# A change to a kernel

A Trainium2 kernel in raw Bass. Each change is traced through the code before it is run; then its result is given, and at the end why.

## The inputs

From the reference program:

~~~python
D_MODEL = 1024
BATCH = 1
SEQ = 512
DEPTH = 1
CHUNK = 64
EPS = 1e-6
NEG = -1e30
SWA_HEADS = 8
SWA_KV_HEADS = 2
SWA_HEAD_DIM = 64
SWA_WINDOW = 128
SWA_WINDOW_CHUNKS = SWA_WINDOW // CHUNK
MLA_HEADS = 8
MLA_Q_RANK = 256
MLA_KV_RANK = 128
MLA_NOPE_DIM = 64
MLA_ROPE_DIM = 32
MLA_V_DIM = 64
MLA_Q_BLOCK = 128
ROPE_THETA = 10000.0
SWA_Q_COLS = SWA_HEADS * SWA_HEAD_DIM
SWA_KV_COLS = SWA_KV_HEADS * SWA_HEAD_DIM
IN_COLS = SWA_Q_COLS + 2 * SWA_KV_COLS + MLA_Q_RANK + MLA_KV_RANK + MLA_ROPE_DIM
D_MIX = SWA_HEADS * SWA_HEAD_DIM + MLA_HEADS * MLA_V_DIM
PEER_HEADS = 8
PEER_N_KEYS = 128
PEER_N_EXPERTS = PEER_N_KEYS * PEER_N_KEYS
PEER_KEY_DIM = 128
PEER_TOPK = 16
PEER_TOKEN_BLOCK = 128
kernel_name = "hybrid_swa_mla_peer_adaln_block"
_drawn_inputs = setup_inputs
def setup_inputs(seed: int = 0) -> dict:
    key = jax.random.key(seed)
    ks = jax.random.split(key, 24)
    f32 = jnp.float32
    L = DEPTH
    def nrm(k, shape, scale):
        return jax.random.normal(k, shape, f32) * scale
    def gain(k, shape):
        return 1.0 + 0.05 * jax.random.normal(k, shape, f32)
    x = jax.random.normal(ks[0], (BATCH, SEQ, D_MODEL), f32)
    c = jax.random.normal(ks[1], (BATCH, D_MODEL), f32)
    positions = (jnp.arange(SEQ, dtype=jnp.int32)[None, :]
                 + jax.random.randint(ks[2], (BATCH, 1), 0, 1024, dtype=jnp.int32))
    return {
        'x': x,
        'c': c,
        'positions': positions,
        'w_ada': nrm(ks[3], (L, D_MODEL, 6 * D_MODEL), 0.5 * D_MODEL ** -0.5),
        'b_ada': nrm(ks[4], (L, 6 * D_MODEL), 0.02),
        'norm1_g': gain(ks[5], (L, D_MODEL)),
        'norm2_g': gain(ks[6], (L, D_MODEL)),
        'w_in': nrm(ks[7], (L, D_MODEL, IN_COLS), D_MODEL ** -0.5),
        'swa_q_norm': gain(ks[8], (L, SWA_HEAD_DIM)),
        'swa_k_norm': gain(ks[9], (L, SWA_HEAD_DIM)),
        'swa_sinks': nrm(ks[10], (L, SWA_HEADS), 1.0),
        'mla_q_a_norm': gain(ks[11], (L, MLA_Q_RANK)),
        'mla_kv_a_norm': gain(ks[12], (L, MLA_KV_RANK)),
        'mla_w_uq': nrm(ks[13], (L, MLA_Q_RANK, MLA_HEADS * (MLA_NOPE_DIM + MLA_ROPE_DIM)), MLA_Q_RANK ** -0.5),
        'mla_w_ukv': nrm(ks[14], (L, MLA_KV_RANK, MLA_HEADS * (MLA_NOPE_DIM + MLA_V_DIM)), MLA_KV_RANK ** -0.5),
        'mla_q_norm': gain(ks[15], (L, MLA_NOPE_DIM + MLA_ROPE_DIM)),
        'mla_k_norm': gain(ks[16], (L, MLA_NOPE_DIM + MLA_ROPE_DIM)),
        'w_out': nrm(ks[17], (L, D_MIX, D_MODEL), D_MIX ** -0.5),
        'peer_w_query': nrm(ks[18], (L, D_MODEL, PEER_HEADS * PEER_KEY_DIM), D_MODEL ** -0.5),
        'peer_sub_keys': nrm(ks[19], (L, PEER_HEADS, 2, PEER_N_KEYS, PEER_KEY_DIM // 2), (PEER_KEY_DIM // 2) ** -0.5),
        'peer_u': nrm(ks[20], (L, PEER_N_EXPERTS, D_MODEL), D_MODEL ** -0.5),
        'peer_v': nrm(ks[21], (L, PEER_N_EXPERTS, D_MODEL), PEER_HEADS ** -0.5),
    }
def setup_inputs(seed=0):
    import zlib
    import numpy as np
    out = dict(_drawn_inputs(seed))
    spreads = {}
    factors = {'norm1_g': 4.591,
     'swa_q_norm': 6.842,
     'swa_k_norm': 7.026,
     'mla_q_a_norm': 8.0,
     'mla_kv_a_norm': 4.289,
     'mla_q_norm': 8.0,
     'mla_k_norm': 8.0,
     'norm2_g': 5.47}
    for name, (base, spread) in spreads.items():
        noise = np.random.default_rng([zlib.crc32(name.encode()), seed]).standard_normal(out[name].shape)
        drawn = base * np.exp(spread * noise) if base else spread * noise
        out[name] = __import__('jax').numpy.asarray(drawn.astype(out[name].dtype))
    for name, factor in factors.items():
        out[name] = (out[name] * factor).astype(out[name].dtype)
    return out
~~~

## The kernel

This version passes the check below. Parts that the changes do not touch are left out, as marked.

~~~python
import concourse.bass as bass
from concourse import mybir
from concourse.alu_op_type import AluOpType as ALU
from contextlib import ExitStack
F32 = mybir.dt.float32
F32R = mybir.dt.float32r
I32 = mybir.dt.int32
U32 = mybir.dt.uint32
ACT = mybir.ActivationFunctionType
X = mybir.AxisListType.X
P = 128
D = 1024
T = 512
KD = D // P
TT = T // P
EPS = 1e-6
NEG = -1e30
SH, SKV, SD = 8, 2, 64
SG = SH // SKV
# ... lines 20 to 23 left out
Z_K = SH * SD
Z_V = Z_K + SKV * SD
# ... lines 26 to 29 left out
PH, NK, KTOP, PD = 8, 128, 16, 64
NT = NK
# ... lines 32 to 37 left out
XR = P // XT
TD = ND * P - XT
SLOTS = PH * KTOP
SU = SLOTS + SLOTS // XR
# ... lines 42 to 48 left out
def slope(h):
    return 2.0 ** (-8.0 * (h + 1) / SH)
def build(nc, xT, c, positions, position_cols, w_ada, b_ada, norm1_g, norm2_g, w_in, swa_q_norm, swa_k_norm,
# ... lines 52 to 54 left out
    with ctx:
        def sem(name):
            return ctx.enter_context(nc.semaphore(name))
        BASE = 16512
# ... lines 59 to 76 left out
        (oT,), _ = region(at1, [("oT", [P, KD, T], F32)])
        (m_late,), _ = region(at0, [("m_late", [P, 2, 2 * MH, QK], F32)])
        (wlo0, whi0, wlo2), _ = region(at0, [("wlo0", [P, KD, CH], F32R), ("whi0", [P, KD, CH], F32R), ("wlo2", [P, KD, CH], F32R)])
        (oTlo,), _ = region(at1, [("oTlo", [P, KD, T], F32R)])
# ... lines 81 to 94 left out
        qTs, kcT = qkc[:, 0, :, :], qkc[:, 1, :, :]
# ... lines 96 to 111 left out
        (qpT,), _ = region(at1, [("qpT", [P, PH, T], F32)])
        (h2hi, h2lo), at3 = region(at2, [("h2hi", [P, KD, T], F32R), ("h2lo", [P, KD, T], F32R)])
        (y_more,), _ = region(at2, [("y_more", [P, D], F32)])
        (h2T,), at_h = region(at3, [("h2T", [P, KD, T], F32)])
        (skT, rstd2), at_h = region(at_h, [("skT", [P, PH, NK], F32), ("rstd2", [P, T], F32)])
        (whi1,), _ = region(at_h, [("whi1", [P, KD, CH], F32R)])
        (oThi,), _ = region(at2, [("oThi", [P, KD, T], F32R)])
        (sout0, sout1), at_h = region(at_h, [("sout0", [P, 2 * PH, NK], F32), ("sout1", [P, 2 * PH, NK], F32)])
        (sout2,), _ = region(at0, [("sout2", [P, 2 * PH, NK], F32)])
# ... lines 121 to 132 left out
        (wS, E, Ef, E2, wg, aa, cc, spread), at_t = region(at_t, [
            ("wS", [P, P], F32), ("E", [P, SLOTS], U32), ("Ef", [P, SLOTS], F32), ("E2", [P, SU - SLOTS], U32),
            ("wg", [P, SU], F32), ("aa", [P, SU], F32), ("cc", [P, SU], F32), ("spread", [P, XT], F32)])
        at_c = max(at_t, at_a)
        at4 = at_c
        raw, at4 = region(at4, [(f"raw{b}", [P, D], F32) for b in range(3)])
        hi, at4 = region(at4, [(f"hi{b}", [P, D], F32R) for b in range(3)])
        lo, at4 = region(at4, [(f"lo{b}", [P, D], F32R) for b in range(3)])
        act_out, at4 = region(at4, [(f"act_out{b}", [P, TD], F32) for b in range(2)])
        rows, at4 = region(at4, [(f"rows{b}", [P, D], F32) for b in range(3)])
        row_res, _ = region(BASE, [(f"row_res{b}", [P, D], F32) for b in range(4)])
        x_part = rows[0]
        rows = [t[:] for t in rows + row_res]
# ... lines 146 to 152 left out
        (y_tok,), at5 = region(at5, [("y_tok", [P, D], F32)])
        assert at5 <= at_t - 2 * SLOTS * 4 - 4 * (3 * SU + 2 * XT)
        ps = ctx.enter_context(nc.psum_tensor("ps", [P, 8, 512], F32))
        ada_ps = ps[:, 7, 0:6 * KD]
        abf = ps[:, 1, 0:2 * SLOTS].rearrange("p (a h k) -> p a h k", a=2, h=PH)
# ... lines 158 to 160 left out
        more = nc.dram_tensor("more", (2, XT, SLOTS), F32).ap()
# ... lines 162 to 192 left out
        zq_sb = sem("zq_sb")
# ... lines 194 to 208 left out
        biased = sem("biased")
# ... lines 210 to 255 left out
        spread_ready = sem("spread_ready")
        row_in = [sem(f"row_in{b}") for b in range(NROWS)]
        row_used = sem("row_used")
        aa_gelu = sem("aa_gelu")
        cc_ready = sem("cc_ready")
# ... lines 261 to 267 stand in the diff
        a_out = [sem(f"a_out{b}") for b in range(2)]
        gate_in = [sem(f"gate_in{b}") for b in range(2)]
        act_back = [sem(f"act_back{b}") for b in range(4)]
        c_mul = sem("c_mul")
        c_hi = sem("c_hi")
# ... lines 273 to 279 left out
        weights_of = {"ada": w_ada, "in": w_in, "out": w_out, "query": peer_w_query}
# ... lines 281 to 288 left out
        ada_order = [j for kind, _, j, _ in chunks if kind == "ada"]
# ... lines 290 to 296 left out
            return ps[0:1, 4 + direct.index(j), :]
        def ada_rows(j):
            at = T * (1 + direct.index(j))
            return pb[:].rearrange("p a j k -> p (a j k)")[0:1, at:at + CH]
        def chunk(n):
# ... lines 302 to 310 stand in the diff
            if kind == "s":
                return [b] if b == 0 else [b - 1, b]
            return list(range(b + 1))
        def p_view(u, kind):
            if kind == "s":
                return pb[:, u % 4, :, :]
            return pb[:, u % 4, :, :].rearrange("p j k -> p (j k)")[:, 0:512].unsqueeze(1)
        def pt_slots(kind, b):
            if kind == "s":
                return [(2 * j + kb - (b - 1), j, (kb - (b - 1)) * P, kb) for j in range(2) for kb in key_tiles(kind, b)]
            return [(kb, 0, kb * P, kb) for kb in key_tiles(kind, b)]
# ... lines 322 to 324 left out
            return q % 6 if q < 2 * TT else 6
        build_at = {p: S0 + (p - 1) * (SEARCH + BUILD) + SEARCH for p in range(1, TT)}
        search_at = {p: build_at[p] - SEARCH for p in range(1, TT)}
        search_at[0] = 0
# ... lines 329 to 335 stand in the diff
        for p in range(1, TT):
# ... lines 337 to 351 stand in the diff
            return (p - 1) * 2 * BUILD + 2 * i + half
        NGROUPS = 2 * sum(steps_of.values())
        def dense(of, k):
            return of[:, k, 0:TD]
        def gathered(of):
            return of[:, :, ND * P:T]
        def gathered_more(of):
            return of[:, :, TD:ND * P].unsqueeze(3).to_broadcast([P, KD, XT, XR])
        block = ctx.enter_context(nc.Block())
        @block.sync
        def _(sp):
            def load_chunk(n):
                at, before = slot[n]
                if before:
                    sp.wait_ge(chunk_used[at], before)
                _, w, j, cols = chunks[n]
                sp.dma_start(chunk(n)[:, :, 0:cols],
                             w[:, j * CH:j * CH + cols].rearrange("(k p) n -> p k n", p=P)).then_inc(chunk_in[at], 16)
            sp.dma_start(cT[:], c).then_inc(c_in, 16)
            sp.dma_start(res[:], xT).then_inc(x_in, 16)
# ... lines 372 to 375 left out
            sp.wait_ge(mt_ps, 4 * TT)
            load_chunk(place["out", 1])
            sp.wait_ge(o_sb, NU)
            for n in range(place["ada", 6], place["ada", 10]):
                load_chunk(n)
            sp.wait_ge(mix_ps, KD)
# ... lines 382 to 388 stand in the diff
                sp.dma_start(raw[m % 3][:], src).then_inc(t_in[m % 3], 16)
            load_chunk(place["ada", 10])
            for m in range(2):
                load_tile(m)
            load_chunk(place["ada", 11])
            load_tile(2)
            sp.wait_ge(x1_ready, KD)
            sp.dma_start(x1, res[:]).then_inc(x1_out, 16)
            for p in range(1, TT):
                sp.wait_ge(s_copied, p + 1)
                sp.dma_start(keys[p], sout[p][:].rearrange("p a n -> p (a n)")).then_inc(s_out[p % 2], 16)
            def send_gates(p, part):
                sp.wait_ge(g_sb, p * 2 * BUILD + 2)
                part_ = slice(part * (NT // GP), (part + 1) * (NT // GP))
                sp.dma_start(gates[p - 1, :, part_, :], stage[:, part_, :]).then_inc(g_out, 16)
            def load_weights(n):
                if n >= 4:
                    sp.wait_ge(c_mul, n - 3)
                if n % GB == 0:
                    b = n // GB
                    sp.dma_start(gate[b % 2][:], gates[:, :, n:n + GB, :].rearrange("a p i t -> p a i t")).then_inc(gate_in[b % 2], 16)
                sp.wait_ge(a_out[n % 2], 16 * (n // 2 + 2))
                sp.dma_start(act_in[n % 4][:], gelus[n]).then_inc(act_back[n % 4], 16)
# ... lines 412 to 418 stand in the diff
                for p in range(2, TT):
                    if 0 <= m - 4 - search_at[p] < GP:
                        send_gates(p - 1, m - 4 - search_at[p])
                if m == build_at[TT - 1] + 6:
                    sp.wait_ge(more_ready, 1)
                    sp.dma_start(more[0], Ef[P - XT:P, :]).then_inc(more_out, 16)
                    sp.dma_start(more[1], IJW[P - XT:P, 2, :, :].rearrange("p h k -> p (h k)")).then_inc(more_out, 16)
                if m == build_at[TT - 1] + 8:
                    sp.wait_ge(more_out, 32)
                    sp.dma_start(E2[:].bitcast(F32), more[0].rearrange("t (r k) -> (t r) k", r=XR)).then_inc(more_in, 16)
                    sp.dma_start(wg[:, SLOTS:SU], more[1].rearrange("t (r k) -> (t r) k", r=XR)).then_inc(more_in, 16)
                if m == tail_at + 4:
                    sp.wait_ge(oh_used, NGROUPS + 2)
                    sp.wait_ge(g_out, 16 * GP * (ND - 1))
# ... lines 433 to 439 left out
            sp.wait_ge(row_used, 2 * SU)
            sp.dma_start(res[:], x1).then_inc(x1_in, 16)
            for d in range(KD):
                sp.wait_ge(y_sb, d + 1)
                sp.dma_start(outT[d], res[:, d, :]).then_inc(out_done, 16)
            sp.wait_ge(out_done, 16 * KD)
        @block.gpsimd
        def _(pool):
# ... lines 448 to 462 left out
            for tt in range(TT):
# ... lines 464 to 467 left out
                nc.gpsimd.tensor_copy(mk[:, :, NOPE:QK],
                                      z[:, tt, Z_KR:Z_KR + ROPE].unsqueeze(1).to_broadcast([P, MH, ROPE])).then_inc(m_built, 1)
            sum_squares(rstd2[:], h2T, sq2, sq2_sum, KD - 1)
            def low_u(m):
                pool.wait_ge(t_hi, m + 1)
                nc.gpsimd.tensor_tensor(lo[m % 3][:], raw[m % 3][:], hi[m % 3][:].bitcast(F32), ALU.subtract).then_inc(u_lo, 1)
            def gather(g):
# ... lines 475 to 478 left out
                if g >= NROWS:
                    pool.wait_ge(row_used, g - NROWS + 1)
                if g == SLOTS:
                    pool.wait_ge(more_in, 32)
                table, slot_ = (u_rows, g) if g < SU else (v_rows, g - SU)
                at = E[:, slot_:slot_ + 1] if slot_ < SLOTS else E2[:, slot_ - SLOTS:slot_ - SLOTS + 1]
                nc.gpsimd.indirect_dma_start(rows[g % NROWS], None, table,
# ... lines 486 to 493 stand in the diff
                    g += 1
            while g < 2 * SU:
                gather(g)
                g += 1
        @block.scalar
        def _(act):
            steps = [0]
            def settled(ins):
                steps[0] += 1
                ins.then_inc(act_step, 1)
                act.wait_ge(act_step, steps[0])
# ... lines 505 to 513 left out
            act.dma_start(g_swa[:, SH, :], swa_k_norm.partition_broadcast(P)).then_inc(small_in, 16)
# ... lines 515 to 517 left out
            act.dma_start(sinks[:], swa_sinks.partition_broadcast(P)).then_inc(small_in, 16)
# ... lines 519 to 526 left out
            nc.scalar.activation(rstd1, ps[:, 6, :], ACT.Sqrt, bias=eps[:], scale=1.0 / D).then_inc(sd1, 1)
# ... lines 528 to 536 left out
            def copy_z(n, tt):
                q = z_order.index(n) * TT + tt
                cols = chunks[place["in", n]][3]
                act.wait_ge(z_ps, q + 1)
                dst, src = z[:, tt, n * CH:n * CH + cols], ps[:, z_bank(q), 0:cols]
                if n == 0:
                    dst = dst.rearrange("p (g v d) -> p v g d", v=SKV, g=SG)
                    src = src.rearrange("p (v g d) -> p v g d", v=SKV, g=SG)
# ... lines 545 to 550 left out
            for tt in range(TT):
# ... lines 552 to 554 left out
                nc.scalar.activation(zsq_k[:, tt, :], z[:, tt, Z_K:Z_V], ACT.Square).then_inc(z_stat, 1)
# ... lines 556 to 563 left out
            nc.scalar.activation(rz[:, :, SH:12], rz[:, :, SH:12], ACT.Sqrt).then_inc(z_sd, 1)
            copy_z(0, 0)
            square_queries(0)
            for tt in range(TT):
                act.wait_ge(zt_ps, tt + 1)
                nc.scalar.activation(kcT[:, :, tt * P:(tt + 1) * P], ps[:, tt, :].rearrange("p (g t) -> p g t", g=4),
# ... lines 570 to 589 left out
            def copy_queries(tt):
                act.wait_ge(zq_ps, tt + 1)
                nc.scalar.activation(qTs[:, :, tt * P:(tt + 1) * P], ps[:, tt, :].rearrange("p (g t) -> p g t", g=SG),
                                     ACT.Copy).then_inc(zq_sb, 1)
            def root_queries(tt):
                act.wait_ge(z_var, 2 + tt)
                nc.scalar.activation(rz[:, tt, 0:SH], rz[:, tt, 0:SH], ACT.Sqrt).then_inc(z_sd, 1)
# ... lines 597 to 627 left out
            def exponentials(u):
                kind, b, _, _ = units[u]
                act.wait_ge(biased, u + 1)
                nk = len(key_tiles(kind, b)) * P
                for j in range(heads_of(kind)):
                    if kind == "s":
                        src = pb[:, u % 4, j, 256 - nk:257]
# ... lines 635 to 641 left out
            def copy_pt(u):
                kind, b, _, _ = units[u]
# ... lines 644 to 646 left out
                slots_ = slice(0, 4) if kind == "s" and b > 0 else slice(1, 4, 2) if kind == "s" else slice(0, b + 1)
# ... lines 648 to 651 left out
            for u in range(NU):
# ... lines 653 to 664 left out
                if 24 <= u < 24 + KD // 2:
                    nc.scalar.activation(oThi[:, u - 24, :], oT[:, u - 24, :], ACT.Copy).then_inc(o_hi, 1)
# ... lines 667 to 671 left out
            for k in range(KD // 2, KD):
                nc.scalar.activation(oThi[:, k, :], oT[:, k, :], ACT.Copy).then_inc(o_hi, 1)
# ... lines 674 to 681 left out
            nc.scalar.activation(rstd2[:], ps[:, 5, :], ACT.Sqrt, bias=eps[:], scale=1.0 / D).then_inc(sd2, 1)
# ... lines 683 to 688 left out
            nc.scalar.activation(spent[:, 2:3], eps[:], ACT.Gelu)
# ... lines 690 to 692 left out
            def high(m):
# ... lines 694 to 698 left out
                nc.scalar.activation(hi[m % 3][:], raw[m % 3][:], ACT.Copy).then_inc(t_hi, 1)
# ... lines 700 to 714 left out
            def gelu(n):
                act.wait_ge(a_ps, n + 1)
                act.wait_ge(a_out[n % 2], 16 * (n // 2 + 1))
                nc.scalar.activation(act_out[n % 2][:], ps[:, DOT_BANKS[n % 2], 0:TD], ACT.Gelu).then_inc(gelu_done, 1)
                act.wait_ge(gelu_done, n + 3)
                act.dma_start(gelus[n], act_out[n % 2][:]).then_inc(a_out[n % 2], 16)
            def weigh_one_hot(p, i, half):
                q = group(p, i, half)
# ... lines 723 to 725 left out
                for t in range(HB):
                    col = (2 * i + half) * HB + t
                    last = nc.scalar.activation(ohW[half][:, t, :], eqI[:, half, t, :], ACT.Copy, scale=wS[:, col:col + 1])
                last.then_inc(ohw_ready, 1)
            def copy_gates(p, i, half):
                q, col = group(p, i, half), (2 * i + half) * HB
                act.wait_ge(oh_used, q + 3)
                nc.scalar.activation(stage[:, :, col:col + HB],
                                     ps[:, 2 + half, :].rearrange("p (t i) -> p i t", t=HB), ACT.Copy).then_inc(g_sb, 1)
# ... lines 735 to 743 left out
            for n in range(NT):
                if n >= 1:
                    high(n + 2)
                if n in building:
                    p, i = building[n]
                    for half in range(2):
                        weigh_one_hot(p, i, half)
                    gelu(n)
                    if i == 0 and p == 1:
                        act.wait_ge(s_out[1], 32)
                    if i == 0 and p >= 2:
                        act.wait_ge(g_out, 16 * GP * (p - 1))
# ... lines 756 to 770 stand in the diff
                if n + 3 < NT:
                    high_c(n + 3)
        @block.tensor
        def _(pe):
            def arrived(n):
# ... lines 776 to 810 left out
            def z_tile(n, tt):
# ... lines 812 to 819 left out
                cols = chunks[at][3]
                for k in range(KD):
                    if q == 0:
                        pe.wait_ge(h_ready, k + 1)
                    last = nc.tensor.matmul(ps[:, z_bank(q), 0:cols], hT[:, k, tt * P:(tt + 1) * P],
                                            chunk(at)[:, k, 0:cols], start=(k == 0), stop=(k == KD - 1))
# ... lines 826 to 836 left out
            for tt in range(TT):
                pe.wait_ge(zn_ready, tt + 1)
                for f, c0 in enumerate((Z_K, Z_CQ, Z_CQ + P, Z_CKV)):
                    last = nc.tensor.transpose(ps[:, tt, f * P:(f + 1) * P], z[:, tt, c0:c0 + P], ident[:])
                last.then_inc(zt_ps, 1)
            def turn_queries(tt):
# ... lines 843 to 845 left out
                for g in range(SG):
# ... lines 847 to 850 left out
            def project(tt):
                cols = slice(tt * P, (tt + 1) * P)
                if tt >= 1:
                    pe.wait_ge(up_sb, 2 * tt - 1)
                for bank, c0, n in ((0, 0, 512), (1, 512, 256)):
                    for k in range(2):
                        last = nc.tensor.matmul(ps[:, bank, 0:n], kcT[:, 1 + k, cols], wuq[:, k, c0:c0 + n],
# ... lines 858 to 861 left out
                for bank, c0 in ((2, 0), (3, 512)):
                    last = nc.tensor.matmul(ps[:, bank, :], kcT[:, 3, cols], wukv[:, c0:c0 + 512], start=True, stop=True)
# ... lines 864 to 877 left out
            turn_heads(0)
            project(3)
            turn_heads(1)
            z_tile(0, 3)
# ... lines 882 to 898 stand in the diff
                                            start=True, stop=True)
                last.then_inc(s_done, 1)
            def transposes(u):
                kind, b, _, _ = units[u]
# ... lines 903 to 905 left out
                for slot, j, c0, _ in pt_slots(kind, b):
                    last = nc.tensor.transpose(ps[:, 4 + u % 2, slot * P:(slot + 1) * P],
                                               p_view(u, kind)[:, j, c0:c0 + P], ident[:])
                last.then_inc(pt_ps, 1)
            def values(u):
                kind, b, sub, j0 = units[u]
                pe.wait_ge(pt_sb, u + 1)
                if u >= 2:
                    pe.wait_ge(o_sb, u - 1)
                tiles = key_tiles(kind, b)
# ... lines 916 to 922 stand in the diff
                    last = nc.tensor.matmul(ps[64 * half:64 * half + 64, 3 * (u % 2) + 3, 0:P], v, pt[:, u % 2, slot, :],
                                            start=(kb == tiles[0]), stop=(kb == tiles[-1]))
                last.then_inc(o_ps, 1)
            for tt in range(3):
# ... lines 927 to 933 left out
            pe.wait_ge(zq_sb, TT)
# ... lines 935 to 995 left out
            def key_scores(tt):
                for h in range(PH):
                    if tt == 0:
                        pe.wait_ge(qp_sb, h + 1)
                    for half in range(2):
                        rows_ = slice(PD * half, PD * (half + 1))
                        last = nc.tensor.matmul(ps[:, 4 * (1 - tt % 2) + 2 * half + h // 4, (h % 4) * P:(h % 4 + 1) * P],
# ... lines 1003 to 1011 left out
            def turn_tokens(part, done):
# ... lines 1013 to 1015 left out
                else:
                    pe.wait_ge(row_used, SLOTS)
                for k in range(KD):
                    cols = slice(k * P, (k + 1) * P)
# ... lines 1020 to 1026 stand in the diff
                    cols = slice(k * P, (k + 1) * P)
                    nc.tensor.matmul(out, hi[n % 3][:, cols], dense(h2hi, k), start=(k == 0), stop=False)
                    nc.tensor.matmul(out, hi[n % 3][:, cols], dense(h2lo, k), start=False, stop=False)
                    last = nc.tensor.matmul(out, lo[n % 3][:, cols], dense(h2hi, k), start=False, stop=(k == KD - 1))
                last.then_inc(a_ps, 1)
            def token_gates(p, i, half):
                q = group(p, i, half)
# ... lines 1034 to 1036 left out
                for t in range(HB):
                    last = nc.tensor.matmul(ps[:, 2 + half, t * P:(t + 1) * P], ohJ[half][:, t, :], ohW[half][:, t, :],
# ... lines 1039 to 1045 left out
            for n in range(NT):
                if n in building:
# ... lines 1048 to 1051 left out
                    for half in range(2):
                        token_gates(p, i, half)
                else:
                    if n == 4:
                        turn_tokens(x_part, 1)
                    if n == tail_at + 1:
                        turn_tokens(y_tok, 2)
                    dot(n)
            def mix(n):
# ... lines 1061 to 1065 left out
                for d in (1, 2, 3, 6, 7, 4, 5, 0) if n == 0 else range(KD):
                    if n == 0 and d == 7:
                        pe.wait_ge(gelu_done, NT + 1)
                    if n == 0 and d == 4:
                        pe.wait_ge(row_used, SU)
                    if n == 0 and d == 0:
                        pe.wait_ge(gelu_done, NT + 2)
                    cols = slice(d * P, (d + 1) * P)
                    out = ps[:, d, 0:TD]
                    nc.tensor.matmul(out, hi[m % 3][:, cols], chi[n % 4][:], start=(n == 0), stop=False)
                    nc.tensor.matmul(out, hi[m % 3][:, cols], clo[n % 4][:], start=False, stop=False)
                    last = nc.tensor.matmul(out, lo[m % 3][:, cols], chi[n % 4][:], start=False, stop=False)
# ... lines 1078 to 1082 left out
            for d in range(KD):
                cols = slice(d * P, (d + 1) * P)
                out = ps[:, d, 0:TD]
                for n in range(NT - 2, NT):
                    m = NT + n
                    nc.tensor.matmul(out, hi[m % 3][:, cols], chi[n % 4][:], start=False, stop=False)
                    nc.tensor.matmul(out, hi[m % 3][:, cols], clo[n % 4][:], start=False, stop=False)
                    nc.tensor.matmul(out, lo[m % 3][:, cols], chi[n % 4][:], start=False, stop=(n == NT - 1))
                if d == 0:
                    pe.wait_ge(row_used, 2 * SU)
                    pe.wait_ge(spread_ready, 1)
                nc.tensor.transpose(ps[:, d, ND * P:T], y_tok[:, cols], ident[:])
                nc.tensor.matmul(ps[:, d, TD:ND * P], y_more[:, cols], spread[:], start=True, stop=True).then_inc(y_ps, 1)
        @block.vector
        def _(dve):
            steps = [0]
            def settled(ins):
                steps[0] += 1
                ins.then_inc(dve_step, 1)
                dve.wait_ge(dve_step, steps[0])
            tt_ = nc.vector.tensor_tensor
# ... lines 1104 to 1120 left out
            def modulation(piece, chunks_done):
                dve.wait_ge(ada_done, chunks_done)
                cols = slice(piece * KD, (piece + 1) * KD)
                settled(tt_(ada[:, cols], ps[:, 3, cols] if piece == 0 else ada_ps[:, cols], b_cols[:, cols], ALU.add))
# ... lines 1125 to 1141 left out
            tt_(g_mla[0:QK, 0:1], g_mla[0:QK, 0:1], g_mla[0:QK, 1:2], ALU.mult)
            settled(tt_(g_swa[:, 0, :], g_swa[:, 0, :], g_swa[:, SH, :], ALU.mult))
            settled(nc.vector.tensor_scalar(g_mla[0:QK, 0:1], g_mla[0:QK, 0:1], QK ** -0.5, None, ALU.mult))
            settled(nc.vector.tensor_scalar(g_swa[:, 0, :], g_swa[:, 0, :], SD ** -0.5, None, ALU.mult))
            nc.vector.tensor_copy(g_swa[:, 1:SKV, :], g_swa[:, 0, :].unsqueeze(1).to_broadcast([P, SKV - 1, SD]))
            nc.vector.tensor_copy(posk, posk_i)
            settled(nc.vector.tensor_copy(posqf[:], posq[:]))
            for sc in range(2):
                settled(tt_(ang[:, :, sc, :], posqf[:].unsqueeze(2).to_broadcast([P, TT, ROPE // 2]),
                            freq[:].unsqueeze(1).to_broadcast([P, TT, ROPE // 2]), ALU.mult))
# ... lines 1152 to 1155 left out
            settled(nc.vector.tensor_scalar(turns, turns, ROUND, None, ALU.subtract))
# ... lines 1157 to 1162 left out
            for b in range(TT):
                k0 = 0 if b else P
                settled(nc.vector.tensor_scalar(distm[:, b, k0:256], posk[:, (b - 1) * P + k0:(b + 1) * P],
                                                posqf[:, b:b + 1], None, ALU.subtract))
                settled(nc.vector.scalar_tensor_tensor(out=distm[:, b, k0:256], in0=distm[:, b, k0:256], scalar=-1.0,
                                                       in1=distm[:, b, k0:256], op0=ALU.mult, op1=ALU.max))
# ... lines 1169 to 1174 left out
            for tt in range(TT):
                dve.wait_ge(z_stat, tt + 1)
                nc.vector.tensor_reduce(ss[:, tt, SH:10], zsq_k[:, tt, :].rearrange("p (h d) -> p h d", d=SD), X, ALU.add)
# ... lines 1178 to 1180 left out
            nc.vector.tensor_scalar(rz[:, :, SH:10], ss[:, :, SH:10], 1.0 / SD, EPS, ALU.mult, ALU.add).then_inc(z_var, 1)
            dve.wait_ge(z_sd, 1)
            settled(nc.vector.reciprocal(rz[:, :, SH:12], rz[:, :, SH:12]))
            for tt in range(TT):
                zh = z[:, tt, Z_K:Z_V].rearrange("p (h d) -> p h d", d=SD)
                zc, zk = z[:, tt, Z_CQ:Z_CKV], z[:, tt, Z_CKV:Z_KR]
                settled(tt_(zh, zh, rz[:, tt, SH:10].unsqueeze(2).to_broadcast([P, SKV, SD]), ALU.mult))
                tt_(zh, zh, g_swa[:, 0:SKV, :], ALU.mult)
# ... lines 1189 to 1192 left out
            def sum_queries(tt):
                dve.wait_ge(zq_stat, tt + 1)
                nc.vector.tensor_reduce(ss[:, tt, 0:SH], zsq_q.rearrange("p (h d) -> p h d", d=SD), X, ALU.add).then_inc(zq_summed, 1)
                dve.wait_ge(zq_summed, tt + 1)
                nc.vector.tensor_scalar(rz[:, tt, 0:SH], ss[:, tt, 0:SH], 1.0 / SD, EPS, ALU.mult, ALU.add).then_inc(z_var, 1)
            dve.wait_ge(trig_ready, 1)
            def rope(tt):
# ... lines 1200 to 1204 left out
                cos = trig[:, tt, 0, :].unsqueeze(1).to_broadcast([P, 2 * MH, 16])
                sin = trig[:, tt, 1, :].unsqueeze(1).to_broadcast([P, 2 * MH, 16])
                t0, t1, t2 = (ropet[:, i, :, :] for i in range(3))
                tt_(t0, x1, cos, ALU.mult)
                tt_(t1, x2, sin, ALU.mult)
                settled(tt_(t2, x1, sin, ALU.mult))
                settled(tt_(x1, t0, t1, ALU.subtract))
                settled(tt_(t0, x2, cos, ALU.mult))
                tt_(x2, t2, t0, ALU.add).then_inc(m_roped, 1)
# ... lines 1214 to 1217 left out
            def norm_heads(tt):
# ... lines 1219 to 1221 left out
                tt_(m, m, mrz[:].unsqueeze(2).to_broadcast([P, 2 * MH, QK]), ALU.mult).then_inc(m_ready, 1)
            def norm_queries(tt):
                dve.wait_ge(z_sd, 2 + tt)
                settled(nc.vector.reciprocal(rz[:, tt, 0:SH], rz[:, tt, 0:SH]))
                zh = z[:, tt, 0:Z_K].rearrange("p (h d) -> p h d", d=SD)
                tt_(zh, zh, rz[:, tt, 0:SH].unsqueeze(2).to_broadcast([P, SH, SD]), ALU.mult).then_inc(zqn_ready, 1)
# ... lines 1228 to 1247 left out
            def bias_and_max(u):
                kind, b, sub, j0 = units[u]
                dve.wait_ge(s_done, u + 1)
                if u >= 4:
                    dve.wait_ge(pt_ps, u - 3)
                nk = len(key_tiles(kind, b)) * P
                if kind == "s":
# ... lines 1255 to 1264 stand in the diff
                    nc.vector.tensor_reduce(nm[:, u % 4, 0:1], ps[:, u % 3, 0:nk], X, ALU.max, negate=True).then_inc(biased, 1)
            def scale_probs(u):
                kind, b, _, _ = units[u]
                dve.wait_ge(exp_done, u + 1)
                nj = heads_of(kind)
                nk = len(key_tiles(kind, b)) * P
                settled(nc.vector.reciprocal(rsm[:, u % 4, 0:nj], sm[:, u % 4, 0:nj]))
                for j in range(nj):
                    v = pb[:, u % 4, j, 256 - nk:256] if kind == "s" else p_view(u, kind)[:, 0, 0:nk]
                    last = nc.vector.tensor_scalar(v, v, rsm[:, u % 4, j:j + 1], None, ALU.mult)
                last.then_inc(p_ready, 1)
            def copy_out(u):
                kind, b, sub, j0 = units[u]
# ... lines 1278 to 1284 stand in the diff
                ins.then_inc(o_sb, 1)
            bias_and_max(0)
            for u in range(NU):
                if u + 1 < NU:
                    bias_and_max(u + 1)
# ... lines 1290 to 1294 left out
            def low_w(key, count):
                dve.wait_ge(w_hi, count)
                whi, wlo = parts[key]
                tt_(wlo[:], chunk(place[key]), whi[:].bitcast(F32), ALU.subtract).then_inc(w_split, 1)
# ... lines 1299 to 1302 left out
            for k in range(KD):
                dve.wait_ge(o_hi, k + 1)
                tt_(oTlo[:, k, :], oT[:, k, :], oThi[:, k, :].bitcast(F32), ALU.subtract).then_inc(o_split, 1)
# ... lines 1306 to 1318 left out
            def low_h2(k):
                dve.wait_ge(h2_hi, k + 1)
                nc.vector.scalar_tensor_tensor(out=h2lo[:, k, :], in0=h2T[:, k, :],
                                               scalar=ada[:, 3 * KD + k:3 * KD + k + 1],
                                               in1=h2hi[:, k, :].bitcast(F32), op0=ALU.add, op1=ALU.subtract).then_inc(h2_split, 1)
# ... lines 1324 to 1334 left out
            def top16(vals, idx, lists, n, pause):
                def settled_after_pause(ins):
                    steps[0] += 1
                    ins.then_inc(dve_step, 1)
# ... lines 1339 to 1355 left out
            def row_dot(g):
                if g == SLOTS:
                    dve.wait_ge(x_tok_ready, 2)
                dve.wait_ge(row_in[g % NROWS], 16 * (g // NROWS + 1))
                row = rows[g % NROWS]
                nc.vector.scalar_tensor_tensor(out=row, in0=row, scalar=1.0, in1=x_tok, op0=ALU.mult, op1=ALU.mult,
                                               accum_out=aa[:, g:g + 1]).then_inc(row_used, 1)
            def search(p, pause):
# ... lines 1364 to 1376 left out
                half = KTOP // 2
                first, second = sv[:, 0, :, :], sv[:, 1, :, :]
                tt_(cand[:, :, 0:half * KTOP].rearrange("p h (i j) -> p h i j", j=KTOP),
                    first[:, :, 0:half].unsqueeze(3).to_broadcast([P, PH, half, KTOP]),
                    second.unsqueeze(2).to_broadcast([P, PH, half, KTOP]), ALU.add)
                settled(tt_(cand[:, :, half * KTOP:NC], first[:, :, half:KTOP], second[:, :, 0:1].to_broadcast([P, PH, half]), ALU.add))
                top16(lambda a: best[:, a, :], lambda a: bi[:, a, :], lambda a: cand[:, a, :], PH, pause)
                tt_(eW[:], best[:], best[:, :, 0:1].to_broadcast([P, PH, KTOP]), ALU.subtract).then_inc(best_ready, 1)
# ... lines 1385 to 1388 left out
                settled(nc.vector.scalar_tensor_tensor(out=bia[:, 0, :, :].bitcast(F32), in0=qr[:, 0, :, :], scalar=float(half),
                                                       in1=qr[:, 1, :, :], op0=ALU.is_ge, op1=ALU.mult))
                tt_(abf[:, 0, :, :], qr[:, 0, :, :], bia[:, 0, :, :].bitcast(F32), ALU.add)
                settled(tt_(abf[:, 1, :, :], qr[:, 1, :, :], bia[:, 0, :, :].bitcast(F32), ALU.subtract))
                for j in range(KTOP):
                    last = nc.vector.scalar_tensor_tensor(
                        out=eq[:, :, :, :, j], in0=abf, scalar=float(j),
                        in1=sixf[:, :, :, j].unsqueeze(3).to_broadcast([P, 2, PH, KTOP]),
# ... lines 1397 to 1406 left out
                out = wg[:, 0:SLOTS].rearrange("p (h k) -> p h k", h=PH) if p == 0 else IJW[:, 2, :, :]
                return tt_(out, eW[:], eR[:].unsqueeze(2).to_broadcast([P, PH, KTOP]), ALU.mult)
            def one_hot(p, i, half):
                q, col = group(p, i, half), (2 * i + half) * HB
                dve.wait_ge(oh_used, q + 1)
                each = iota[:].unsqueeze(1).to_broadcast([P, HB, P])
                tt_(eqI[:, half, :, :], each, ps[:, 6, col:col + HB].unsqueeze(2).to_broadcast([P, HB, P]), ALU.is_equal)\
                    .then_inc(eq_ready, 1)
                tt_(ohJ[half][:], each, ps[:, 6, P + col:P + col + HB].unsqueeze(2).to_broadcast([P, HB, P]), ALU.is_equal)\
                    .then_inc(oh_ready, 1)
            tt_(x_part[:].rearrange("p (k c) -> p k c", k=KD), gathered(h2hi).bitcast(F32), gathered(h2lo).bitcast(F32), ALU.add)\
# ... lines 1418 to 1424 left out
            settled(nc.vector.memset(aa[:], 0.0))
            nc.vector.tensor_reduce(spread[:], ident[:].rearrange("p (t r) -> p t r", r=XR), X, ALU.add).then_inc(spread_ready, 1)
            g = 0
            def fill(count):
                nonlocal g
                for _ in range(min(count, SLOTS - g)):
                    row_dot(g)
                    g += 1
            for p in range(1, TT):
                pauses = 0
                def pause():
                    nonlocal pauses
                    fill((pauses + 1) * FILL[p] // PAUSES - pauses * FILL[p] // PAUSES)
                    pauses += 1
                search(p, pause).then_inc(ijw_ready, 1)
                assert pauses == PAUSES
# ... lines 1441 to 1445 left out
                for i in range(steps_of[p]):
                    for half in range(2):
                        one_hot(p, i, half)
                    fill(products(i))
            assert g == SLOTS
            def weigh(n):
# ... lines 1452 to 1460 left out
                tt_(c[:, 0:sent].rearrange("p (a t) -> p a t", t=P), a[:, 0:sent].rearrange("p (a t) -> p a t", t=P),
                    gate[b % 2][:, :, r, :], ALU.mult)
                tt_(c[:, sent:TD], a[:, sent:TD], stage[:, n, 0:TD - sent], ALU.mult).then_inc(c_mul, 1)
            def low_c(n):
                dve.wait_ge(c_hi, n + 1)
                tt_(clo[n % 4][:], cf[n % 2][:], chi[n % 4][:].bitcast(F32), ALU.subtract).then_inc(c_lo, 1)
            def low_v(n):
                m = NT + n
                dve.wait_ge(t_hi, m + 1)
                tt_(lo[m % 3][:], raw[m % 3][:], hi[m % 3][:].bitcast(F32), ALU.subtract).then_inc(v_lo, 1)
            def row_sum(n):
                g = SU + n
                dve.wait_ge(row_in[g % NROWS], 16 * (g // NROWS + 1))
                dve.wait_ge(cc_ready, 1)
                if n == SLOTS:
                    dve.wait_ge(a_ps, NT)
                row, y = rows[g % NROWS], y_tok if n < SLOTS else y_more
                if n in (0, SLOTS):
                    nc.vector.tensor_scalar(y[:], row, cc[:, n:n + 1], None, ALU.mult).then_inc(row_used, 1)
                else:
                    dve.wait_ge(row_used, g)
                    nc.vector.scalar_tensor_tensor(out=y[:], in0=row, scalar=cc[:, n:n + 1], in1=y[:],
                                                   op0=ALU.mult, op1=ALU.add).then_inc(row_used, 1)
            dve.wait_ge(oh_used, NGROUPS + 2)
# ... lines 1485 to 1500 stand in the diff
            weigh(2)
            low_c(1)
            low_v(0)
            low_c(2)
            low_v(1)
            for n in range(NT):
                if n + 3 < NT:
                    weigh(n + 3)
                if n + 2 < NT:
# ... lines 1510 to 1516 stand in the diff
            for d in range(KD):
                dve.wait_ge(y_ps, NT - 2 + d + 1)
                nc.vector.scalar_tensor_tensor(out=res[:, d, :], in0=ps[:, d, :], scalar=ada[:, 5 * KD + d:5 * KD + d + 1],
                                               in1=res[:, d, :], op0=ALU.mult, op1=ALU.add).then_inc(y_sb, 1)
def kernel(**inputs):
    import numpy as np
    import concourse.bacc as bacc
    from concourse.bass_utils import run_bass_kernel_spmd as run
    a = {n: np.asarray(v) for n, v in inputs.items()}
    def cols(v):
        return np.ascontiguousarray(v.reshape(-1, P).T)
    sent = {
        "xT": np.ascontiguousarray(a["x"][0].T.reshape(KD, P, T).transpose(1, 0, 2)),
        "c": cols(a["c"][0]),
        "positions": np.ascontiguousarray(a["positions"][0]),
        "position_cols": cols(a["positions"][0]),
        "w_ada": a["w_ada"][0], "b_ada": cols(a["b_ada"][0]),
        "norm1_g": cols(a["norm1_g"][0]), "norm2_g": cols(a["norm2_g"][0]),
        "w_in": a["w_in"][0],
        "swa_q_norm": a["swa_q_norm"][0], "swa_k_norm": a["swa_k_norm"][0], "swa_sinks": a["swa_sinks"][0],
# ... lines 1537 to 1543 stand in the diff
        "v_tiles": a["peer_v"][0].reshape(NT, P, D),
    }
    sent = {n: np.ascontiguousarray(v) for n, v in sent.items()}
    nc = bacc.Bacc("TRN2", target_bir_lowering=False, num_devices=1)
    args = {n: nc.dram_tensor(f"in_{n}", v.shape, mybir.dt.from_np(v.dtype), kind="ExternalInput").ap()
# ... lines 1549 to 1552 left out
    return np.ascontiguousarray(r.results[0]["out_T"].reshape(D, T).T)[None]
~~~

## The check

Each version is built for the chip and then run in the instruction-level simulator with its race detector on. The run must end, and the outputs must be finite and agree with the reference within bounds. A version can fail by a data race, a semaphore race, a deadlock, NaN or inf, wrong values, a read of memory that it has not written, or a refusal by the build. The simulator fills memory that was never written with NaN and refuses most reads of bytes that still belong to an earlier tile.

## Change 1, to the kernel above

~~~diff
--- before.py
+++ after.py
@@ -261,7 +261,6 @@
         t_in = [sem(f"t_in{b}") for b in range(3)]
         t_hi = sem("t_hi")
         u_lo = sem("u_lo")
-        own_lo = sem("own_lo")
         v_lo = sem("v_lo")
         a_ps = sem("a_ps")
         gelu_done = sem("gelu_done")
@@ -302,9 +301,12 @@
             at = slot[n][0]
             return ring[at][:] if at < 3 else spare[at - 3]
         NSMALL = 11
-        units = [("s", b, kv, j) for b in range(TT) for kv in range(SKV) for j in (0, 2)] + \
+        units = [("s", b, None, g) for b in range(TT) for g in range(SG)] + \
                 [("m", b, h, 0) for b in range(TT) for h in range(MH)]
         NU = len(units)
+        NSU = TT * SG
+        def score_bank(u, half):
+            return (0, 1, 2, 7)[2 * (u % 2) + half]
         def heads_of(kind):
             return 2 if kind == "s" else 1
         def key_tiles(kind, b):
@@ -329,7 +331,7 @@
         steps_of = {p: BUILD if p < TT - 1 else BUILD - XT // (2 * HB) for p in range(1, TT)}
         tail_at = build_at[TT - 1] + steps_of[TT - 1]
         building = {build_at[p] + i: (p, i) for p in range(1, TT) for i in range(steps_of[p])}
-        FILL, PAUSES, EARLY, MORE = {1: 15, 2: 9, 3: 9}, 15, 4, 4
+        FILL, PAUSES, MORE = {1: 12, 2: 10, 3: 10}, 15, 4
         def products(i):
             return 3 if i % 5 == 3 else 2
         row_step = []
@@ -337,15 +339,10 @@
             row_step += [search_at[p] + 1 + j * PAUSES // FILL[p] for j in range(FILL[p])]
             row_step += [build_at[p] + i for i in range(steps_of[p]) for _ in range(products(i))]
         assert len(row_step) >= SLOTS
-        sums_at = [n for n in range(NT) for _ in range(2 if n % MORE == MORE - 1 else 1)][:SU - EARLY]
-        more_at = tail_at + 5 + (SU - SLOTS) // 3
-        row_step = row_step[:SLOTS] + [tail_at + 2 + j // 3 for j in range(SU - SLOTS)] + \
-            [more_at + 1 + j // 3 for j in range(EARLY)] + [NT + n for n in sums_at]
+        sums_at = [n for n in range(NT) for _ in range(2 if n % MORE == MORE - 1 else 1)][:SU]
+        more_at = tail_at + 3 + (SU - SLOTS) // 2
+        row_step = row_step[:SLOTS] + [tail_at + 2 + j // 2 for j in range(SU - SLOTS)] + [NT + n for n in sums_at]
         assert len(row_step) == 2 * SU
-        own_low = [tail_at + 3 + 2 * j for j in range((SU - SLOTS) // 6 + 1)]
-        def low_done(m):
-            mine = sum(o <= m for o in own_low)
-            return (own_lo, mine) if m in own_low else (u_lo, m + 1 - mine)
         x_tok = ps[:, 4:6, :].rearrange("p a c -> p (a c)")
         v_rows = v_tiles.rearrange("n p d -> (n p) d")
         def group(p, i, half):
@@ -382,7 +379,7 @@
             sp.dma_start(skT[:], sub_keys).then_inc(sk_in, 16)
             def load_tile(m):
                 if 3 <= m < NT + 3:
-                    sp.wait_ge(*low_done(m - 3))
+                    sp.wait_ge(u_lo, m - 2)
                 elif m >= NT + 3:
                     sp.wait_ge(v_lo, m - NT - 2)
                 src = u_tiles[m] if m < NT else v_tiles[m - NT]
@@ -412,7 +409,7 @@
             for m in range(3, NT + 2):
                 load_tile(m)
                 for p in range(1, TT):
-                    if m == search_at[p - 1] + 10:
+                    if m == (6 if p == 1 else build_at[p - 1] + 3):
                         sp.wait_ge(s_free, p)
                         sp.wait_ge(s_out[p % 2], 16 * ((p + 1) // 2))
                         sp.dma_start(s[:].rearrange("p a n -> p (a n)"), keys[p]).then_inc(s_in, 16)
@@ -486,8 +483,7 @@
                                              bass.IndirectOffsetOnAxis(ap=at, axis=0)).then_inc(row_in[g % NROWS], 16)
             g = 0
             for m in range(NT):
-                if m not in own_low:
-                    low_u(m)
+                low_u(m)
                 most = g + (1 if m < build_at[1] else 3)
                 while g < min(2 * SU, most) and (row_step[g - NROWS] <= m - 2 if g >= NROWS else m >= S0 + 3 + g):
                     gather(g)
@@ -756,15 +752,15 @@
                     for half in range(2):
                         copy_gates(p, i, half)
                     continue
+                if n == more_at:
+                    act.wait_ge(row_used, SU)
+                    nc.scalar.activation(cc[:], aa[:], ACT.Gelu).then_inc(aa_gelu, 1)
                 if n >= NT - 3:
                     high_c(n - (NT - 3))
                 gelu(n)
                 for p in range(TT):
                     if n == search_at[p] + (9 if p == 0 else 14):
                         weights(p)
-                if n == more_at + 1:
-                    act.wait_ge(row_used, SU)
-                    nc.scalar.activation(cc[:], aa[:], ACT.Gelu).then_inc(aa_gelu, 1)
             for n in range(NT):
                 if n + 2 < NT:
                     high(NT + n + 2)
@@ -882,17 +878,19 @@
             def scores(u):
                 kind, b, sub, j0 = units[u]
                 if u == 0:
-                    pe.wait_ge(zq_sb, 2)
-                if u >= 3:
+                    pe.wait_ge(zq_sb, 3)
+                if 2 <= u < NSU + 3:
+                    pe.wait_ge(biased, min(u - 1, NSU))
+                if u >= NSU:
                     pe.wait_ge(exp_done, u - 2)
                 q = slice(b * P, (b + 1) * P)
                 tiles = key_tiles(kind, b)
                 keys_ = slice(tiles[0] * P, (b + 1) * P)
                 if kind == "s":
-                    rows = slice(sub * SD, (sub + 1) * SD)
-                    for j in range(2):
-                        c0 = j * 256 + (256 - len(tiles) * P)
-                        last = nc.tensor.matmul(ps[:, u % 3, c0:c0 + len(tiles) * P], qTs[rows, j0 + j, q], kcT[rows, 0, keys_],
+                    c0 = 512 - len(tiles) * P
+                    for half in range(2):
+                        rows = slice(half * SD, (half + 1) * SD)
+                        last = nc.tensor.matmul(ps[:, score_bank(u, half), c0:512], qTs[rows, j0, q], kcT[rows, 0, keys_],
                                                 start=True, stop=True)
                 else:
                     last = nc.tensor.matmul(ps[:, u % 3, 0:len(tiles) * P], qkT[0:QK, sub, q], qkT[0:QK, MH + sub, keys_],
@@ -916,7 +914,7 @@
                 for slot, j, _, kb in pt_slots(kind, b):
                     half = j if kind == "s" else sub % 2
                     if kind == "s":
-                        v = z[:, kb, Z_V + sub * SD:Z_V + (sub + 1) * SD]
+                        v = z[:, kb, Z_V + half * SD:Z_V + (half + 1) * SD]
                     else:
                         v0 = sub * (NOPE + VD) + NOPE
                         v = kvm[:, kb, v0:v0 + VD]
@@ -1020,7 +1018,7 @@
                     last = nc.tensor.transpose(x_tok[:, cols], part[:, cols], ident[:])
                 last.then_inc(x_tok_ready, 1)
             def dot(n):
-                pe.wait_ge(*low_done(n))
+                pe.wait_ge(u_lo, n + 1)
                 pe.wait_ge(gelu_done, n + 1)
                 out = ps[:, DOT_BANKS[n % 2], 0:TD]
                 for k in range(KD):
@@ -1255,10 +1253,10 @@
                     k0 = 256 - nk
                     for j in range(2):
                         nc.vector.scalar_tensor_tensor(out=pb[:, u % 4, j, k0:256], in0=distm[:, b, k0:256],
-                                                       scalar=-slope(sub * SG + j0 + j), in1=ps[:, u % 3, j * 256 + k0:j * 256 + 256],
+                                                       scalar=-slope(j * SG + j0), in1=ps[:, score_bank(u, j), 256 + k0:512],
                                                        op0=ALU.mult, op1=ALU.add)
-                    h0 = sub * SG + j0
-                    settled(nc.vector.tensor_copy(pb[:, u % 4, :, 256:257], sinks[:, h0:h0 + 2].unsqueeze(2)))
+                    settled(nc.vector.tensor_copy(pb[:, u % 4, :, 256:257],
+                                                  sinks[:].rearrange("p (j g) -> p j g", g=SG)[:, :, j0:j0 + 1]))
                     nc.vector.tensor_reduce(nm[:, u % 4, :], pb[:, u % 4, :, k0:257], X, ALU.max, negate=True).then_inc(biased, 1)
                 else:
                     settled(nc.vector.memset(ps[0:64, u % 3, b * P + 64:(b + 1) * P], NEG))
@@ -1278,7 +1276,7 @@
                 dve.wait_ge(o_ps, u + 1)
                 cols = slice(b * P, (b + 1) * P)
                 if kind == "s":
-                    ins = nc.vector.tensor_copy(oT[:, 2 * sub + j0 // 2, cols], ps[:, 3 * (u % 2) + 3, 0:P])
+                    ins = nc.vector.tensor_copy(oT[:, j0, cols], ps[:, 3 * (u % 2) + 3, 0:P])
                 else:
                     rows = slice(64 * (sub % 2), 64 * (sub % 2) + 64)
                     ins = nc.vector.tensor_copy(oT[rows, 4 + sub // 2, cols], ps[rows, 3 * (u % 2) + 3, 0:P])
@@ -1485,16 +1483,10 @@
             tt_(y_tok[:].rearrange("p (k t r) -> p k t r", k=KD, r=XR), gathered_more(h2hi).bitcast(F32), gathered_more(h2lo).bitcast(F32), ALU.add)\
                 .then_inc(x_cols, 1)
             for g in range(SLOTS, SU):
-                if (g - SLOTS) % 6 == 0:
-                    m = own_low[(g - SLOTS) // 6]
-                    dve.wait_ge(t_hi, m + 1)
-                    tt_(lo[m % 3][:], raw[m % 3][:], hi[m % 3][:].bitcast(F32), ALU.subtract).then_inc(own_lo, 1)
                 row_dot(g)
             dve.wait_ge(aa_gelu, 1)
             dve.wait_ge(more_in, 32)
             tt_(cc[:], cc[:], wg[:], ALU.mult).then_inc(cc_ready, 1)
-            for n in range(EARLY):
-                row_sum(n)
             weigh(0)
             weigh(1)
             low_c(0)
@@ -1510,7 +1502,7 @@
                     low_v(n + 2)
                 for j, at in enumerate(sums_at):
                     if at == n:
-                        row_sum(EARLY + j)
+                        row_sum(j)
                 if n + 3 < NT:
                     low_c(n + 3)
             dve.wait_ge(x1_in, 16)
@@ -1537,7 +1529,8 @@
         "mla_q_a_norm": a["mla_q_a_norm"][0], "mla_kv_a_norm": a["mla_kv_a_norm"][0],
         "mla_w_uq": a["mla_w_uq"][0], "mla_w_ukv": a["mla_w_ukv"][0],
         "mla_norms": np.stack([a["mla_q_norm"][0], a["mla_k_norm"][0]], 1),
-        "w_out": a["w_out"][0], "peer_w_query": a["peer_w_query"][0],
+        "w_out": np.concatenate([a["w_out"][0][:SH * SD].reshape(SKV, SG, SD, D).transpose(1, 0, 2, 3).reshape(SH * SD, D),
+                                 a["w_out"][0][SH * SD:]]), "peer_w_query": a["peer_w_query"][0],
         "sub_keys": a["peer_sub_keys"][0].transpose(1, 3, 0, 2).reshape(P, PH, NK),
         "u_tiles": a["peer_u"][0].reshape(NT, P, KD, P).transpose(0, 3, 2, 1).reshape(NT, P, D),
         "u_rows": a["peer_u"][0],
~~~

### Trace

1. Hunks in order.
 - `own_lo` is deleted.
 - `units` for kind "s" becomes (b, None, g). `NSU` and `score_bank` are new and touch PSUM banks 0, 1, 2 and 7.
 - `FILL` becomes 12/10/10, and `EARLY` goes. `sums_at`, `more_at` and `row_step` change, and `own_low`/`low_done` go.
 - `load_tile` waits on `u_lo`. The `keys[p]` reload moves to other tile indices.
 - The pool runs `low_u` for every m.
 - The scalar gelu of `aa` moves to `n == more_at`, before `gelu(n)`.
 - `scores` gets new waits and banks. `values` picks V by half. `dot` waits on `u_lo`.
 - `bias_and_max` reads the new banks, slopes and sinks. `copy_out` writes `oT[:, j0]`.
 - The vector tail loses its low splits and early sums. The host permutes `w_out`.

2. Is the head mapping consistent? `copy_z` stores queries as `p g v d`, so group g of `qTs` has KV head 0 on partitions 0-63 and KV head 1 on 64-127. `qTs[rows, j0, q]` with half v is head v*4+g. The slope uses `j * SG + j0`, the same head. The sinks view `p (j g)` sliced at `j0:j0+1` is [P,2,1], matching `pb[:, u % 4, :, 256:257]`. K uses `kcT[rows, 0, keys_]` and V uses `Z_V + half * SD`, both KV head `half`.

3. Is the output order right? `values` puts half v at partitions 64v, and `copy_out` writes chunk j0. Chunk g therefore holds head g, then head 4+g. The host's reshape (2,4,64,D) and transpose (1,0,2,3) orders rows as g, v, d. Rows 512 onward stay. These agree for g=0 (heads 0, 4) and g=3 (heads 3, 7). `sub` is None for "s", and every printed use of `sub` lies in an "m" branch or an m-side conditional.

4. Do the columns match? For one key tile (b=0), the write is 384:512. The reader has nk=128, k0=128, and reads 256+128:512. For two tiles both are 256:512. Each is at most one bank.

5. Do two row tiles meet in one bank? Half 0 is on rows 0-63 and half 1 on 64-127, so they can run concurrently. The Trainium skill's PSUM page says different row tiles may not write one bank together. `score_bank` gives (0,1) for even u and (2,7) for odd u, so each half has its own bank, and each bank always sees the same half among "s" units.

6. Is bank reuse ordered? u=2 waits `biased` ≥ 1, meaning unit 0 has been read from banks 0 and 1. u=15 waits 14, which covers unit 13 in banks 2 and 7. u=16 (bank 1) waits min(15,16)=15, covering unit 14. u=17 (bank 2) waits 16, covering unit 15. u=18 (bank 0) waits 16. u=19 leaves that range but waits `exp_done` ≥ 17, so the exponentials of unit 16 (bank 1) are done. `biased` follows the settled copy after both bank reads. The exponentials of "s" units read `pb`, not PSUM, so dropping `exp_done` frees nothing early. `pb` itself is still held by `pt_ps, u - 3`.

7. Does u=1 overwrite queries still being copied? `copy_queries(tt)` reads bank tt. Unit 0 needs banks 0 and 1 and unit 1 needs bank 2, hence `zq_sb` ≥ 3. It could hang if the third `turn_queries` came after `scores(0)` on TensorE. The call order is in lines 927-933, left out. The printed text has `for tt in range(3):` just before them and a `zq_sb, TT` wait after, which fits the turns being issued earlier.

8. Does bank 7 harm `ada_ps`? Its columns are 0:48, while scores touch 256:512, so data does not overlap. `start=True` clears the bits of the bank, not its data, and TensorE issues whole groups in order, so finished columns survive. Would a collision arise from a modulation read or an ada matmul during the sliding-window units? Ada chunks 6 and 7 load after `o_sb, NU` and 10-11 later, so these are after attention. The places where chunks 4, 5, 8 and 9 are multiplied and where `modulation` is called for the gate piece are left out. This stays the main uncertainty. The rows of `direct` start at bank 4; `ada_rows` fits at most three in `pb` (2080 floats), so they reach bank 6 at most.

9. Tail counts. `own_low` had (SU-SLOTS)//6+1 entries for a loop over SU-SLOTS rows, and SU-SLOTS equals XT. With XT=32, SU is 160. `sums_at` has 160 candidates, none cut, the last at n=127. `row_step` is 128+32+160 = 320 = 2*SU, so the assert holds. With HB=4 and BUILD=16, the products are 35+35+26=96, plus FILL 32 gives 128 ≥ 128. `fill` clamps, so `g == SLOTS`.

10. Could the pool block in a gather that needs a later `low_u`? The last extra row, g=159, needs `row_step[152]` = tail_at+14, so m = tail_at+16. It waits for row 152. Row 128 needs `x_tok_ready` 2, from TensorE at n = tail_at+1, whose tiles the pool has already split: gather 135, the first to wait for row 128, is at m ≥ tail_at+4. Gather 166 waits `row_used` 160 at tail_at+19, and the vector rows need nothing later from the pool. No cycle.

11. The scalar wait at `more_at` = tail_at+3+16 = tail_at+19. `high(n + 2)` precedes it, so tiles to tail_at+21 are available, past the tail_at+16 needed for row 159. The old code acted at `more_at + 1` = tail_at+16, after `gelu(n)`. TensorE may stall on `gelu_done`, but its `turn_tokens` is 18 steps behind. `cc_ready` still follows `aa_gelu`.

12. `u_lo` now counts every tile: `load_tile(m)` waits m-2, i.e. tile m-3 split, and `dot(n)` waits n+1. At m=130 the wait is 128, which the pool reaches. No wait on `own_lo` remains in printed lines.

13. Key reload: for p=1 at m=6 the sync queue waits `s_free` 1 with tiles to 6 already issued. Search 0 works on scores made before the loop, and `weights(0)` at n=9 comes after the candidate search. For p=2 the place is build_at[1]+3, well before search 2 starts at build_at[1]+16; p=3 is alike. In search 1, row 11 is gathered by S0+14, while the scalar queue's `weights` wait at S0+14 leaves tiles to S0+16 usable. `s_out[1]` is shared by p=1 and p=3 exports; the wait value is unchanged.

14. Without the early sums, `row_sum(0)` still initialises `y_tok` by `tensor_scalar`, and n=128 initialises `y_more` after `a_ps, NT`. Each later sum waits `row_used, g`. The final transpose waits 2*SU.

15. Weighing: mapping, waits and counts close. The riskiest access is the score write into bank 7; against its own reader it is closed by `pe.wait_ge(biased, min(u - 1, NSU))`, against ada work only by unseen placement. A pass is forecast, with a PSUM bank conflict as the first alternative and a hang at `zq_sb, 3` behind it.

Verdict before the run: it passes the check (chance of passing: 80 in 100).

### Result

The version passed the check. It also gave the right result on a Trainium2 chip.

## Why change 1 passed

A near version deadlocked:

~~~text
DeadlockException: Deadlock detected!
simulate(): machine quiescent with 41 timeline(s) still parked — deadlock:
  core 0 I-11230: parked on SemWait { wait: SyncWait { sync_type: semaphore, id: 222, ant_name: Some("gelu_done"), wait_mode: sem_ge_imm, wait_value: Some(128), wait_reg: None }, receive_overhead_ns: 29 }
  core 0 I-11
~~~

From that version to this one:

~~~diff
--- before.py
+++ after.py
@@ -341,5 +341,5 @@
         assert len(row_step) >= SLOTS
         sums_at = [n for n in range(NT) for _ in range(2 if n % MORE == MORE - 1 else 1)][:SU]
-        more_at = tail_at + 4 + (SU - SLOTS) // 2
+        more_at = tail_at + 3 + (SU - SLOTS) // 2
         row_step = row_step[:SLOTS] + [tail_at + 2 + j // 2 for j in range(SU - SLOTS)] + [NT + n for n in sums_at]
         assert len(row_step) == 2 * SU
@@ -753,4 +753,7 @@
                         copy_gates(p, i, half)
                     continue
+                if n == more_at:
+                    act.wait_ge(row_used, SU)
+                    nc.scalar.activation(cc[:], aa[:], ACT.Gelu).then_inc(aa_gelu, 1)
                 if n >= NT - 3:
                     high_c(n - (NT - 3))
@@ -759,7 +762,4 @@
                     if n == search_at[p] + (9 if p == 0 else 14):
                         weights(p)
-                if n == more_at + 1:
-                    act.wait_ge(row_used, SU)
-                    nc.scalar.activation(cc[:], aa[:], ACT.Gelu).then_inc(aa_gelu, 1)
             for n in range(NT):
                 if n + 2 < NT:
~~~

The tight place is the scalar queue near the end of the first `for n in range(NT)` loop. From n = 125 (`if n >= NT - 3`) it runs `high_c(0)`, which needs the product of `weigh(0)`. On the vector queue `weigh(0)` stands behind `dve.wait_ge(aa_gelu, 1)`. So the gelu of `aa` must be issued before that `high_c`. The rule is in the code: an in-order queue may not wait for work that needs one of its own later instructions.

The near version issued it after `gelu(n)` at `more_at + 1`. With SU-SLOTS = 32 that is tail_at+21. The passing version issues it at `n == more_at`, tail_at+19, and before `high_c`, so even n = 125 would be safe.

The message fits. `gelu(n)` brings `gelu_done` to n + 3, so 128 comes from `gelu(125)`. That instruction stands behind `high_c(0)`, and `dot(127)` waits for 128, likely I-11230. Then tail_at is at least 104. The kernel before the change used `more_at + 1` = tail_at+16 after `gelu(n)`; its pass bounds tail_at at 108. The values of tail_at and the body of `high_c` are not printed. The chip's right result is a separate run.

The trace in hindsight. The forecast was right. Step 11 recounted tail_at+19 and tile supply correctly but never asked whether `high_c(n - (NT - 3))` comes first, the real danger; its order `cc_ready` after `aa_gelu` was only half of the cycle. Steps 2 to 6 did decide the attention part. Step 7 rested on left-out call order, step 8 on unseen ada placement, and steps 9 to 11 on guessed XT, HB and BUILD. The pass settles the doubts about `zq_sb` and, for the simulated run, bank 7.

To carry over. When a one-time instruction is pinned to a loop index on an in-order queue, compare that index with the first iteration whose other work depends on it, and check their order inside an iteration where both fall.
